# A change to a kernel

A Trainium2 kernel in raw Bass. Each change is traced through the code before it is run; then its result is given, and at the end why.

## The inputs

From the reference program:

~~~python
D_MODEL = 1024
BATCH = 1
SEQ = 256
DEPTH = 2
N_MIXERS = 2
N_A_LAYERS = (DEPTH + N_MIXERS - 1) // N_MIXERS
N_B_LAYERS = DEPTH // N_MIXERS
ATTN_HEAD_DIM = 128
ATTN_HEADS = D_MODEL // ATTN_HEAD_DIM
MOBA_BLOCK = 256
MOBA_TOPK = 3
Q_CHUNK = 128
ROPE_THETA = 10000.0
SSM_EXPAND = 2
SSM_D_INNER = SSM_EXPAND * D_MODEL
SSM_HEAD_DIM = 64
SSM_HEADS = SSM_D_INNER // SSM_HEAD_DIM
SSM_GROUPS = 8
SSM_HEADS_PER_GROUP = SSM_HEADS // SSM_GROUPS
SSM_STATE = 128
SSM_CONV = 4
SSM_CHUNK = 128
SSM_CONV_DIM = SSM_D_INNER + 2 * SSM_GROUPS * SSM_STATE
SSM_IN_DIM = SSM_D_INNER + SSM_CONV_DIM + SSM_HEADS
D_FF = 2816
EPS = 1e-6
DEPTH_2 = 1
HG_HEADS = 8
HG_DK = 128
HG_DV = D_MODEL // HG_HEADS
HG_CHUNK = 64
RET_HEADS = 8
RET_DV = D_MODEL // RET_HEADS
RET_DK = RET_DV // 2
RET_CHUNK = 128
ROPE_BASE = 10000.0
HG_Q = HG_HEADS * HG_DK
HG_V = HG_HEADS * HG_DV
RET_Q = RET_HEADS * RET_DK
RET_V = RET_HEADS * RET_DV
D_IN = sum(SPLITS)
_drawn_inputs = setup_inputs
def setup_inputs(seed=0):
    out = dict(first_inputs(seed))
    for name, value in second_inputs(seed + 1).items():
        if name != "x":
            out[name + "_2"] = value
    return out
def setup_inputs(seed=0):
    import zlib
    import numpy as np
    out = dict(_drawn_inputs(seed))
    spreads = {}
    factors = {'attn_q_norm': 4.641,
     'attn_k_norm': 5.414,
     'ssm_conv_b': 3.041,
     'norm_g_2': 6.492,
     'b_ada_2': 6.115,
     'hg_lb_logits_2': 8.0,
     'hg_norm_g_2': 8.0,
     'ret_norm_g_2': 8.0}
    for name, (base, spread) in spreads.items():
        noise = np.random.default_rng([zlib.crc32(name.encode()), seed]).standard_normal(out[name].shape)
        drawn = base * np.exp(spread * noise) if base else spread * noise
        out[name] = __import__('jax').numpy.asarray(drawn.astype(out[name].dtype))
    for name, factor in factors.items():
        out[name] = (out[name] * factor).astype(out[name].dtype)
    return out
~~~

## The kernel

This version passes the check below. Parts that the changes do not touch are left out, as marked.

~~~python
from contextlib import ExitStack
import numpy as np
import concourse.bass as bass
from concourse import mybir
F32 = mybir.dt.float32
R32 = mybir.dt.float32r
I32 = mybir.dt.int32
U32 = mybir.dt.uint32
ALU = mybir.AluOpType
ACT = mybir.ActivationFunctionType
X_AXIS = mybir.AxisListType.X
P = 128
SEQ = 256
TT = SEQ // P
# ... lines 15 to 35 left out
HG_C = 64
LEVELS = 6
RH = 8
RDK = 64
RHALF = RDK // 2
SLOTS = 3
BUSY_BEFORE_X, BUSY_AFTER_X = 10, 4
BUSY_BEFORE_XN = 14
UNIT = 4 * 512
PARTS = 2
TWO_PI_HI = 6.28125
TWO_PI_MID = float(np.round((2 * np.pi - TWO_PI_HI) * 2 ** 20) / 2 ** 20)
TWO_PI_LO = float(2 * np.pi - TWO_PI_HI - TWO_PI_MID)
ROUND = 1.5 * 2.0 ** 23
def first_constants():
    i = np.arange(P)
    ident = np.eye(P)
    causal = np.where(i[None, :] <= i[:, None], 0.0, MASKED)
    runsum = (i[:, None] <= i[None, :]) * 1.0
    freq = np.broadcast_to(10000.0 ** (-np.arange(HALF) / HALF), (P, HALF))
    head = i[:, None]
    group_of_head = (head // HPG == np.arange(GROUPS)) * 1.0
    head_in_group = (head % HPG == np.arange(HPG)) * 1.0
    return np.concatenate([ident, causal, causal.T, runsum, np.ones((P, P)), freq, group_of_head, head_in_group],
                          1).astype(np.float32)
FIRST = {"ident": (0, P), "causal": (P, P), "causal_t": (2 * P, P), "runsum": (3 * P, P), "ones": (4 * P, P),
         "freq": (5 * P, HALF), "group_of_head": (5 * P + HALF, GROUPS), "head_in_group": (5 * P + HALF + GROUPS, HPG)}
FIRST_W = 5 * P + HALF + GROUPS + HPG
def second_constants():
    i = np.arange(P)
    s, t = i[:, None], i[None, :]
    own = i[:, None] // HG_C * HG_C + np.arange(HG_C)[None, :]
    masks = [s == own]
    for level in range(1, LEVELS + 1):
        b, h = 2 ** level, 2 ** (level - 1)
        masks.append((s // b == own // b) & (s % b < h) & (own % b >= h))
    masks = np.concatenate([m * 1.0 for m in masks], 1)
    gamma = np.log(1.0 - 2.0 ** (-5.0 - np.arange(RH)))
    rel = t - s
    decay = np.concatenate([np.where(rel >= 0, np.exp(g * np.maximum(rel, 0)), 0.0) * RDK ** -0.5 for g in gamma], 1)
    xi = np.concatenate([np.exp(gamma[2 * j + (i[:, None] >= RDK)] * (t + 1.0)) for j in range(RH // 2)], 1)
    zeta = np.exp(gamma[None, :] * (P - 1.0 - i[:, None])) * RDK ** -0.5
    inv = 1.0 / (10000.0 ** np.linspace(0.0, 1.0, RHALF))
    ang = np.arange(SEQ)[:, None] * inv.astype(np.float32).astype(np.float64)[None, :]
    cos = np.cos(ang).reshape(TT, P, RHALF).transpose(1, 0, 2).reshape(P, TT * RHALF)
    sin = np.sin(ang).reshape(TT, P, RHALF).transpose(1, 0, 2).reshape(P, TT * RHALF)
    keep = np.broadcast_to((np.arange(SEQ) % HG_C != 0) * 1.0, (P, SEQ))
    return np.concatenate([masks, decay, xi, zeta, cos, sin, keep], 1).astype(np.float32)
SECOND, _at = {}, 0
for _name, _w in (("levels", (LEVELS + 1) * HG_C), ("decay", RH * P), ("xi", RH // 2 * P), ("zeta", RH),
                  ("cos", TT * RHALF), ("sin", TT * RHALF), ("keep", SEQ)):
    SECOND[_name] = (_at, _w)
    _at += _w
SECOND_W = _at
ROWS, _at = {}, 0
for _name, _n in (("ffn1_norm", 16), ("mix_norm", 16), ("ffn2_norm", 16), ("norm_g_2", 8), ("ssm_norm", 16),
                  ("ssm_conv_b", 32), ("c_2", 8), ("hg_lb_logits_2", 16)):
    ROWS[_name] = (_at, _n)
    _at += _n
assert _at == P
STAGES = [("ffn1_0", 3 * NFC), ("qkv", 12), ("wo", 4), ("ffn2_0", 3 * NFC), ("ffn1_1", 3 * NFC), ("ssm_xbc", 10),
          ("ssm_dt", 1), ("ssm_xbc_last", 6), ("ssm_z", 8), ("ssm_out", 8), ("ffn2_1", 3 * NFC), ("in2", 36),
          ("out2", 4)]
FFNS = ("ffn1_0", "ffn2_0", "ffn1_1", "ffn2_1")
FIRST_UNIT, UNITS = {}, 0
for _name, _n in STAGES:
    FIRST_UNIT[_name] = UNITS
    UNITS += _n
def place(unit, step=0, per=0):
    return unit + per * step, unit % SLOTS, unit // SLOTS + per // SLOTS * step
def build(nc, w, out):
    with ExitStack() as ctx:
        sems = {}
        def sem(name):
            if name not in sems:
                sems[name] = ctx.enter_context(nc.semaphore(name))
            return sems[name]
        counts = {}
        def in_order(engine, name):
            def order(*instructions):
                for i in instructions:
                    i.then_inc(sem(name), 1)
# ... lines 118 to 124 stand in the diff
            assert offset + size <= nc.sbuf_usable_end, (name, offset + size - nc.sbuf_usable_end)
            return t, offset + -(-size // 64) * 64
        def keep(name, shape, dt=F32):
            t, top[0] = at(top[0], name, shape, dt)
            return t
        def region(start):
            end = [start]
            def take(name, shape, dt=F32):
                t, end[0] = at(end[0], name, shape, dt)
                return t
            return take, end
        x = keep("x", [P, TT, D])
        hT = keep("hT", [P, KD, 2, SEQ], R32)
        hT_hi, hT_lo = hT[:, :, 0, :], hT[:, :, 1, :]
        raw = keep("raw", [P, SLOTS, UNIT])
        w_hi = keep("w_hi", [P, SLOTS, UNIT], R32)
        w_lo = keep("w_lo", [P, SLOTS, UNIT], R32)
        ffn_tiles = top[0]
        silu_g = keep("silu_g", [P, 2, SEQ])
        hid = keep("hid", [P, 2, SEQ])
        last_hidT_hi, _ = at(ffn_tiles, "last_hidT_hi", [P, 2, SEQ], R32)
        last_hidT_lo, _ = at(ffn_tiles + 4 * TT * FC, "last_hidT_lo", [P, 2, SEQ], R32)
        rstd_diag, _ = at(top[0], "rstd_diag", [P, TT, P])
        hidT_hi = keep("hidT_hi", [P, 2, SEQ], R32)
        hidT_lo = keep("hidT_lo", [P, 2, SEQ], R32)
        const1 = keep("const1", [P, FIRST_W])
        cols = keep("cols", [P, P])
        taps = keep("taps", [P, P])
        sumsq = keep("sumsq", [P, 2, TT])
        meansq = keep("meansq", [P, TT])
# ... lines 155 to 168 stand in the diff
            return const1[:, a:a + n]
        ident, ones = c1("ident"), c1("ones")
        def col(name, n, count=1):
            a = ROWS[name][0] + n
            return cols[:, a:a + count]
        start, start_end = region(WORK + 8192)
        rows_in = start("rows_in", [P, P])
        taps_in = start("taps_in", [P, P])
        pos_i = start("pos_i", [P, TT], I32)
        pos_f = start("pos_f", [P, TT])
        angle = start("angle", [P, 2, TT, HALF])
        turns = start("turns", [P, 2, TT, HALF])
        trig = start("trig", [P, 2, TT, HALF])
        norm, _ = region(WORK)
        xn = norm("xn", [P, TT, D])
        SEEN = (slice(0, P), slice(P, 3 * P))
        r, r_end = region(WORK)
        oT_hi = (r("oT_hi", [P, 4, SEQ], R32), hT_hi[:, 4:8, :])
        oT_lo = (r("oT_lo", [P, 4, SEQ], R32), hT_lo[:, 4:8, :])
        r, r_end = region(WORK + 8192)
        late_start = (nc.sbuf_usable_end - 6 * 1024) // 64 * 64
        rope_c = {}
        late, _ = region(late_start)
        for name in ("q", "k"):
            for part in ("cos", "sin"):
                rope_c[name, part] = late(f"{name}_{part}", [P, TT, 2, HALF])
        gains = late("qk_gains", [P, 2, HD])
        qk = r("qk", [P, TT, 2 * D])
        v_sb = r("v_sb", [P, TT, D])
        qk_sq = r("qk_sq", [P, TT, 512])
        qk_ss = r("qk_ss", [P, TT, 2 * HEADS])
        qk_ms = r("qk_ms", [P, TT, 2 * HEADS])
        qk_rstd = r("qk_rstd", [P, TT, 2 * HEADS])
        rope_a = r("rope_a", [P, TT, 4, HD])
        rope_b = r("rope_b", [P, TT, 4, HD])
        qkT = r("qkT", [P, 2, 2, SEQ])
        prob = r("prob", [P, 2, 3 * P])
        probT = r("probT", [P, 2, 3 * P])
        top_s = r("top_s", [P, HEADS, TT])
        bias_s = r("bias_s", [P, HEADS, TT])
        sum_s = r("sum_s", [P, HEADS, TT])
        inv_s = r("inv_s", [P, HEADS, TT])
        assert max(r_end[0], start_end[0]) <= late_start
        r, r_end = region(WORK)
        conv = r("conv", [P, 2, 4, SEQ])
        r, r_end = region(WORK)
        cum_late = r("cum_late", [P, 2 * HPG, SEQ])
        z = r("z", [P, TT, DI])
        y = r("y", [P, TT, DI])
        r2, r2_end = region(r_end[0])
        xs = r("xs", [P, TT, DI])
        bcT = r("bcT", [P, 2 * GROUPS, SEQ])
        yT_hi = r2("yT_hi", [P, KI, SEQ], R32)
        yT_lo = r2("yT_lo", [P, KI, SEQ], R32)
        r2, r2_end = region(r_end[0])
        xT = r("xT", [P, 2, 4, SEQ])
        xdt = r2("xdt", [P, 2, HPG, SP])
        x_skip = r2("x_skip", [P, 2, HPG, SP])
        cross = r2("cross", [P, 2, HPG, P])
        head_rows, _ = at(r2_end[0] - 4 * SEQ, "head_rows", [P, SEQ])
        per_head = {n: r(n, [P, SH]) for n in ("dt_bias", "a_rate", "d_skip", "rest")}
        per_token = {n: r(n, [P, TT, SH]) for n in ("dt_raw", "dt_exp", "dt_a", "dt_b", "dt_s", "dt_p", "dt", "a_dt",
                                                    "a_sum")}
        cum_early = r("cum_early", [P, 2 * HPG, SEQ])
        cum_dram = nc.dram_tensor("cum_rows", [SH, SEQ], F32, kind="Internal")
        y_ss = r("y_ss", [P, TT, GROUPS])
        y_ms = r("y_ms", [P, TT, GROUPS])
        y_rstd = r("y_rstd", [P, TT, GROUPS])
        assert r2_end[0] <= r_end[0]
        second = {}
        r, r_end = region(WORK)
        for zone in ("exp", "pair", "query", "key", "sum", "value", "ret_qk", "ret_v", "out_gate"):
            second[zone] = r_end[0]
            r_end[0] += 8192
        second["att"] = ffn_tiles
        def zoned(zone, name, shape, dt=F32, offset=0):
            return at(second[zone] + offset, name, shape, dt)[0]
        ada_in = zoned("pair", "ada_in", [P, 2, 3 * D])
        ada = zoned("sum", "ada", [P, 3 * D], offset=12 * D)
        h_tmp = zoned("pair", "h_tmp", [P, KD, SEQ])
# ... lines 249 to 399 left out
        def norm_pool(pool, n):
# ... lines 401 to 405 left out
            pool.tensor_tensor(rstd[:, :], meansq[:, :], neg_half[:, 0:TT], ALU.pow).then_inc(sem("rstd"), 1)
        def rstd_diag_pool(pool):
            pool.wait_ge(sem("const1_in"), 32)
            for t in range(TT):
                pool.tensor_scalar(rstd_diag[:, t, :], ident, rstd[:, t:t + 1], 1.0, ALU.mult, ALU.mult)\
                    .then_inc(sem("rstd_diag"), 1)
            pool.tensor_scalar(half_rstd[:, :], rstd[:, :], 0.5, 0.0, ALU.mult, ALU.add)\
                .then_inc(sem("rstd_diag"), 1)
# ... lines 414 to 434 left out
        def norm_pe(pe, n, deferred, xn_before=0):
            for k in range(KD):
                for t in range(TT):
                    if k % 4 == 0:
                        if not deferred:
                            pe.wait_ge(sem(f"xn_{t}"), xn_before + k // 4 + 1)
                        elif n:
                            pe.wait_ge(sem("x_added"), 4 * (n - 1) + 2 * (k // 4) + t + 1)
                        else:
                            pe.wait_ge(sem("x_in"), 16 * TT)
                    m = pe.transpose(psum[:, turned_x_bank(n, k), (k % 2) * SEQ + t * P:(k % 2) * SEQ + (t + 1) * P],
                                     (x if deferred else xn)[:, t, k * P:(k + 1) * P], ident)
                m.then_inc(sem("xT"), 1)
        GATE_BANKS, UP_BANKS, RSTD_BANK = (0, 1), (2, 3), 5
        def ffn_sp(sp, f, names, layer):
            u0 = FIRST_UNIT[f]
            gate, up, down = (w[n][layer] for n in names)
            gate = gate.rearrange("(k p) n -> p k n", p=P)
            up = up.rearrange("(k p) n -> p k n", p=P)
            down = down.rearrange("(c k p) n -> p c k n", k=2, p=P)
            def columns(u, src, c, step=0, per=0):
                dst = raw[:, u % SLOTS, :].rearrange("p (k n) -> p k n", k=KD)
                cs = bass.ds(c * FC, FC)
                load_unit(sp, u, [(dst[:, k:k + 4, :], src[:, k:k + 4, cs]) for k in (0, 4)], step, per)
            def first_gate():
                dst = raw[:, 0, :].rearrange("p (k n) -> p k n", k=KD)
                for k in range(0, KD, 2):
                    sp.dma_start(dst[:, k:k + 2, :], gate[:, k:k + 2, 0:FC])\
                      .then_inc(sem("first_in" if k < 4 else "landed_0"), 16)
            def down_rows(u, c, step=0, per=0):
                dst = raw[:, u % SLOTS, :].rearrange("p (k n) -> p k n", k=2)
                rows = down[:, bass.ds(c, 1), :, :].rearrange("p c k n -> p (c k) n")
                load_unit(sp, u, [(dst[:, k:k + 1, :], rows[:, k:k + 1, :]) for k in range(2)], step, per)
            if u0:
                columns(u0, gate, 0)
            else:
                first_gate()
            columns(u0 + 1, up, 0)
            columns(u0 + 2, gate, 1)
            down_rows(u0 + 3, 0)
            columns(u0 + 4, up, 1)
            with sp.Fori(2, NFC - 1) as c:
                columns(u0 + 5, gate, c, c - 2, 3)
                down_rows(u0 + 6, c - 1, c - 2, 3)
                columns(u0 + 7, up, c, c - 2, 3)
            columns(u0 + 3 * NFC - 4, gate, NFC - 1)
            columns(u0 + 3 * NFC - 3, up, NFC - 1)
            down_rows(u0 + 3 * NFC - 2, NFC - 2)
            down_rows(u0 + 3 * NFC - 1, NFC - 1)
        def ffn_pe(pe, f, n, before_last=None):
            u0, done = FIRST_UNIT[f], NFC * FFNS.index(f)
            def columns(u, banks, step=0, per=0, ready=False, half_way=None):
                n_, slot, _ = place(u, step, per)
                if u:
                    pe.wait_ge(sem("lo_ready"), n_ + 1)
                hi, lo = (part[:, slot, :].rearrange("p (k n) -> p k n", k=KD) for part in (w_hi, w_lo))
                for k in range(KD):
                    if half_way and k == KD // 2:
                        half_way()
                    if u == 0 and k < 6:
                        pe.wait_ge(sem("first_lo"), k // 2 + 1)
                    elif u == 0:
                        pe.wait_ge(sem("lo_ready"), 1)
                    if ready:
                        pe.wait_ge(sem("hT"), KD * n + k + 1)
                    for i in range(2):
                        both = psum[:, banks[i], :].rearrange("p (s n) -> p s n", s=2)
                        a, b = (part[:, k, i * P:(i + 1) * P] for part in (hi, lo))
                        if k:
                            pe.matmul(both[:, 0, :], b, hT_hi[:, k, :], start=False, stop=False, skip_group_check=True)
                        m = pe.matmul(both, a, hT[:, k, :, :], start=k == 0, stop=k == KD - 1, skip_group_check=True)
                        if k == 0:
                            pe.matmul(both[:, 0, :], b, hT_hi[:, k, :], start=False, stop=False, skip_group_check=True)
                m.then_inc(sem("unit_used"), 1)
            def gate(u, c, step=0, per=0):
                pe.wait_ge(sem("ffn_read"), 2 * (done + c) - 1)
                columns(u, GATE_BANKS, step, per)
            def up(u, c, step=0, per=0):
                pe.wait_ge(sem("ffn_read"), 2 * (done + c))
                columns(u, UP_BANKS, step, per)
# ... lines 515 to 521 stand in the diff
                pe.wait_ge(sem("lo_ready"), n_ + 1)
                pe.wait_ge(sem("ffn_hidT"), done + c + 1)
                hi, lo = (part[:, slot, :].rearrange("p (k n) -> p k n", k=2) for part in (w_hi, w_lo))
                for k in range(2):
                    for t in range(TT):
                        a, b = hidT_hi[:, k, t * P:(t + 1) * P], hidT_lo[:, k, t * P:(t + 1) * P]
                        for h in range(2):
                            to, cs = psum[:, 4 + 2 * t + h, :], slice(512 * h, 512 * h + 512)
                            pe.matmul(to, a, hi[:, k, cs], start=first and k == 0, stop=False)
                            pe.matmul(to, a, lo[:, k, cs], start=False, stop=False)
                            m = pe.matmul(to, b, hi[:, k, cs], start=False, stop=False)
                m.then_inc(sem("unit_used"), 1)
            def last_down(u, c):
                hi, lo = (part[:, u % SLOTS, :].rearrange("p (k n) -> p k n", k=2) for part in (w_hi, w_lo))
                pe.wait_ge(sem("lo_ready"), u + 1)
                pe.wait_ge(sem("ffn_hidT"), done + c + 1)
                for h in range(2):
                    cs = slice(512 * h, 512 * h + 512)
                    for t in range(TT):
                        for k in range(2):
                            to = psum[:, 4 + 2 * t + h, :]
                            a, b = last_hidT_hi[:, k, t * P:(t + 1) * P], last_hidT_lo[:, k, t * P:(t + 1) * P]
                            pe.matmul(to, a, hi[:, k, cs], start=False, stop=False)
                            pe.matmul(to, a, lo[:, k, cs], start=False, stop=False)
                            m = pe.matmul(to, b, hi[:, k, cs], start=False, stop=k == 1)
                        m.then_inc(sem("unit_used" if h and t else "down_part"), 1)
            columns(u0, GATE_BANKS, ready=True)
            columns(u0 + 1, UP_BANKS, half_way=row_of_rstd)
            gate(u0 + 2, 1)
            down(u0 + 3, 0, first=True)
            up(u0 + 4, 1)
            with pe.Fori(2, NFC - 1) as c:
                gate(u0 + 5, c, c - 2, 3)
                down(u0 + 6, c - 1, c - 2, 3)
                up(u0 + 7, c, c - 2, 3)
            gate(u0 + 3 * NFC - 4, NFC - 1)
            up(u0 + 3 * NFC - 3, NFC - 1)
            down(u0 + 3 * NFC - 2, NFC - 2)
            pe.wait_ge(sem("ffn_read"), 2 * (done + NFC))
            if before_last:
                before_last(pe)
            last_down(u0 + 3 * NFC - 1, NFC - 1)
        def ffn_act(act, f, n):
            u0, done = FIRST_UNIT[f], NFC * FFNS.index(f)
            def gate_part(u, c, step=0, per=0):
                act.wait_ge(sem("unit_used"), place(u, step, per)[0] + 1)
                act.wait_ge(sem("ffn_hid"), done + c)
                b = GATE_BANKS[0]
                act.activation(silu_g[:, :, :], psum[:, b:b + 2, SEQ:2 * SEQ], ACT.Copy).then_inc(sem("ffn_part"), 1)
            def up_part(u, c, step=0, per=0):
                act.wait_ge(sem("unit_used"), place(u, step, per)[0] + 1)
                act.wait_ge(sem("ffn_hidT"), done + c)
                b = UP_BANKS[0]
                act.activation(hid[:, :, :], psum[:, b:b + 2, SEQ:2 * SEQ], ACT.Copy).then_inc(sem("ffn_part"), 1)
            def silu(c):
                act.wait_ge(sem("gate_scaled"), done + c + 1)
                act.activation(silu_g[:, :, :], silu_g[:, :, :], ACT.Silu).then_inc(sem("ffn_silu"), 1)
            def hidden_hi(c, to=hidT_hi):
                act.wait_ge(sem("ffn_hid"), done + c + 1)
                act.activation(to[:, :, :], hid[:, :, :], ACT.Copy).then_inc(sem("ffn_hidT_hi"), 1)
            gate_part(u0, 0)
            split_hi(act, u0 + SLOTS)
            up_part(u0 + 1, 0)
            silu(0)
            hidden_hi(0)
            split_hi(act, u0 + 1 + SLOTS)
            gate_part(u0 + 2, 1)
            split_hi(act, u0 + 2 + SLOTS)
            silu(1)
            split_hi(act, u0 + 3 + SLOTS)
            up_part(u0 + 4, 1)
            hidden_hi(1)
            split_hi(act, u0 + 4 + SLOTS)
            with act.Fori(2, NFC - 1) as c:
                gate_part(u0 + 5, c, c - 2, 3)
                split_hi(act, u0 + 5 + SLOTS, c - 2, 3)
                silu(c)
                split_hi(act, u0 + 6 + SLOTS, c - 2, 3)
                up_part(u0 + 7, c, c - 2, 3)
                hidden_hi(c)
# ... lines 602 to 609 left out
        def ffn_dve(dve, f, before_last=None, with_ada=False):
# ... lines 611 to 623 left out
                dve.tensor_tensor(hid[:, :, :], psum[:, b:b + 2, 0:SEQ], hid[:, :, :], ALU.add)\
                   .then_inc(sem("ffn_read"), 1)
            def times_gate(c):
                dve.wait_ge(sem("ffn_read"), 2 * (done + c) + 2)
                dve.wait_ge(sem("ffn_silu"), done + c + 1)
                dve.tensor_tensor(hid[:, :, :], hid[:, :, :], silu_g[:, :, :], ALU.mult).then_inc(sem("ffn_hid"), 1)
            def hidden_lo(c, hi=hidT_hi, lo=hidT_lo):
                dve.wait_ge(sem("ffn_hidT_hi"), done + c + 1)
                dve.tensor_tensor(lo[:, :, :], hid[:, :, :], hi[:, :, :].bitcast(F32), ALU.subtract)\
                   .then_inc(sem("ffn_hidT"), 1)
            gate_sum(0)
            split_lo(dve, u0 + SLOTS)
            dve.wait_ge(sem("rstd_turned"), FFNS.index(f) + 1)
            in_order(dve, "vector_order")(dve.tensor_copy(rstd_row[:, :], psum[:, RSTD_BANK, 0:SEQ]))
            gate_scale(0)
            up_sum(0)
            times_gate(0)
            hidden_lo(0)
            split_lo(dve, u0 + 1 + SLOTS)
            gate_sum(1)
            gate_scale(1)
            split_lo(dve, u0 + 2 + SLOTS)
            split_lo(dve, u0 + 3 + SLOTS)
            up_sum(1)
            times_gate(1)
            hidden_lo(1)
            split_lo(dve, u0 + 4 + SLOTS)
            if with_ada:
                for c in range(2, NFC - 1):
                    k, u = c - 2, u0 + 5 + SLOTS + 3 * (c - 2)
                    gate_sum(c)
                    gate_scale(c)
                    ada_dve(dve, k, 0)
                    split_lo(dve, u)
                    ada_dve(dve, k, 1)
                    split_lo(dve, u + 1)
                    ada_dve(dve, k, 2)
                    up_sum(c)
                    times_gate(c)
                    hidden_lo(c)
                    split_lo(dve, u + 2)
            else:
                with dve.Fori(2, NFC - 1) as c:
                    gate_sum(c)
                    gate_scale(c)
                    split_lo(dve, u0 + 5 + SLOTS, c - 2, 3)
                    split_lo(dve, u0 + 6 + SLOTS, c - 2, 3)
                    up_sum(c)
                    times_gate(c)
                    hidden_lo(c)
                    split_lo(dve, u0 + 7 + SLOTS, c - 2, 3)
            gate_sum(NFC - 1)
            gate_scale(NFC - 1)
            dve.wait_ge(sem("rstd_diag"), (TT + 1) * (FFNS.index(f) + 1))
            split_lo(dve, u0 + 3 * NFC - 4 + SLOTS)
            up_sum(NFC - 1)
            times_gate(NFC - 1)
            hidden_lo(NFC - 1, last_hidT_hi, last_hidT_lo)
            split_lo(dve, u0 + 3 * NFC - 3 + SLOTS)
            if before_last:
                before_last(dve)
            for h in range(2):
                cs = slice(512 * h, 512 * h + 512)
                for t in range(TT):
                    if h and t:
                        dve.wait_ge(sem("unit_used"), u0 + 3 * NFC)
                    else:
                        dve.wait_ge(sem("down_part"), 3 * FFNS.index(f) + 2 * h + t + 1)
                    dve.scalar_tensor_tensor(x[:, t, cs], psum[:, 4 + 2 * t + h, :], half_rstd[:, t:t + 1], x[:, t, cs],
                                             ALU.mult, ALU.add).then_inc(sem("x_added"), 1)
        def start_sp(sp):
            for t in range(TT):
                sp.dma_start(x[:, t, :], w["x"][0, t * P:(t + 1) * P, :]).then_inc(sem("x_in"), 16)
        def load_rows(engine, names, landed):
            for name in names:
                a, n = ROWS[name]
                engine.dma_start(rows_in[a:a + n, :], w[name].rearrange("l (r c) -> (l r) c", c=P))\
                      .then_inc(sem(landed), 16)
        def start_act_loads(act):
            act.dma_start(const1[:, 0:P], w["first_constants"][:, 0:P]).then_inc(sem("const1_in"), 16)
# ... lines 704 to 711 stand in the diff
            load_rows(pool, list(ROWS)[1:], "rows_in")
            pool.dma_start(taps_in[:, :], w["ssm_conv_w"][0].rearrange("t (r c) -> (t r) c", c=P))\
                .then_inc(sem("rows_in"), 16)
            pool.dma_start(pos_i[:, :], w["positions"][0].rearrange("(t p) -> p t", p=P),
                           allow_slow_non_contiguous=True).then_inc(sem("pos_in"), 16)
            pool.dma_start(gains[:, 0, :], w["attn_q_norm"][0].partition_broadcast(P)).then_inc(sem("pos_in"), 16)
            pool.dma_start(gains[:, 1, :], w["attn_k_norm"][0].partition_broadcast(P)).then_inc(sem("pos_in"), 16)
        def angles_pool(pool):
            order = in_order(pool, "gpsimd_order")
            pool.wait_ge(sem("pos_in"), 64)
            order(pool.tensor_copy(pos_f[:, :], pos_i[:, :]))
            order(*(pool.tensor_scalar(angle[:, a, t, :], c1("freq"), pos_f[:, t:t + 1], 1.0, ALU.mult, ALU.mult)
                    for a in range(2) for t in range(TT)))
            order(pool.tensor_scalar(turns[:, 0, :, :], angle[:, 0, :, :], 1 / (2 * np.pi), 0.0, ALU.mult, ALU.add),
                  pool.tensor_scalar(turns[:, 1, :, :], angle[:, 1, :, :], 1 / (2 * np.pi), 0.25, ALU.mult, ALU.add))
            order(pool.tensor_scalar(turns[:, :, :, :], turns[:, :, :, :], ROUND, None, ALU.add))
            order(pool.tensor_scalar(turns[:, :, :, :], turns[:, :, :, :], ROUND, None, ALU.subtract))
            for part in (TWO_PI_HI, TWO_PI_MID, TWO_PI_LO):
                order(pool.tensor_scalar(trig[:, :, :, :], turns[:, :, :, :], -part, 0.0, ALU.mult, ALU.add))
                order(pool.tensor_tensor(angle[:, :, :, :], trig[:, :, :, :], angle[:, :, :, :], ALU.add))
            order(pool.tensor_scalar(angle[:, 1, :, :], angle[:, 1, :, :], np.pi / 2, 0.0, ALU.add, ALU.add))
            limit = 3.1415925
            order(pool.tensor_scalar(angle[:, :, :, :], angle[:, :, :, :], -limit, None, ALU.max))
            pool.tensor_scalar(angle[:, :, :, :], angle[:, :, :, :], limit, None, ALU.min)\
                .then_inc(sem("angles"), 1)
        ADA_PIECES = 3
        def ada_pool(pool):
            src = w["w_ada_2"][0].rearrange("(k p) n -> p k n", p=P)
            order = in_order(pool, "gpsimd_order")
            order(pool.memset(ada[:, :], 0.0))
            pool.dma_start(ada[0:1, :], w["b_ada_2"]).then_inc(sem("b_ada_in"), 16)
            for k in range(KD):
                if k >= 2:
                    pool.wait_ge(sem("ada"), ADA_PIECES * (k - 1))
                pool.dma_start(ada_in[:, k % 2, :], src[:, k, :]).then_inc(sem(f"ada_in_{k % 2}"), 16)
        def ada_dve(dve, k, piece):
            if k == 0:
                dve.wait_ge(sem("silu_c"), 1)
                dve.wait_ge(sem("b_ada_in"), 16)
            else:
                dve.wait_ge(sem("ada"), ADA_PIECES * (k - 1) + piece + 1)
            dve.wait_ge(sem(f"ada_in_{k % 2}"), 16 * (k // 2 + 1))
            cs = slice(D * piece, D * (piece + 1))
            dve.scalar_tensor_tensor(ada[:, cs], ada_in[:, k % 2, cs], silu_c[:, k:k + 1], ada[:, cs],
                                     ALU.mult, ALU.add).then_inc(sem("ada"), 1)
        def keep_busy(pe, count):
            for _ in range(count):
                pe.matmul(psum[:, 0, :], hidT_lo[:, 0, 0:P], hidT_lo[:, :, :], start=True, stop=True)
        def start_pe(pe):
            pe.wait_ge(sem("zeros"), 1)
            keep_busy(pe, BUSY_BEFORE_X)
            pe.wait_ge(sem("const1_in"), 32)
            n = ROWS["ffn1_norm"][1]
            pe.transpose(psum[:, 5, 0:n], rows_in[0:n, :], ident[0:n, 0:n]).then_inc(sem("rows_turned"), 1)
            norm_pe(pe, 0, True)
            keep_busy(pe, BUSY_AFTER_X)
        def other_vectors_pe(pe):
            pe.wait_ge(sem("rows_in"), 16 * len(ROWS))
            pe.wait_ge(sem("cols"), 1)
            pe.transpose(psum[:, 3, 0:P], rows_in[:, :], ident)
            pe.transpose(psum[:, 3, P:2 * P], taps_in[:, :], ident).then_inc(sem("rows_turned"), 1)
        def other_vectors_dve(dve):
            n = ROWS["ffn1_norm"][1]
            dve.wait_ge(sem("rows_turned"), 2)
            dve.tensor_copy(cols[:, n:P], psum[:, 3, n:P]).then_inc(sem("cols"), 1)
            dve.tensor_copy(taps[:, :], psum[:, 3, P:2 * P]).then_inc(sem("cols"), 1)
        def start_act(act):
            start_act_loads(act)
            act.wait_ge(sem("const1_in"), 32)
            act.activation(table_use[:, :], ident[:, 0:1], ACT.Copy)
            act.wait_ge(sem("cols"), 1)
            def first_hi(k):
                cs = slice(k * UNIT // 4, (k + 1) * UNIT // 4)
                act.activation(w_hi[:, 0, cs], raw[:, 0, cs], ACT.Copy).then_inc(sem("first_hi" if k < 3 else "hi_ready"), 1)
            hT_hi_tiles(act, 0, ("ffn1_norm", 0), (0, 1))
            act.wait_ge(sem("first_in"), 16 * PARTS)
            first_hi(0)
            first_hi(1)
            hT_hi_tiles(act, 0, ("ffn1_norm", 0), (2, 3))
            act.wait_ge(sem("landed_0"), 16 * PARTS)
# ... lines 792 to 837 left out
        def gate2_pe(pe):
            pe.wait_ge(sem("ada"), ADA_PIECES * KD)
            for h in range(2):
                m = pe.matmul(psum[:, h, :], ones, ada[:, 2 * D + 512 * h:2 * D + 512 * (h + 1)],
# ... lines 842 to 848 left out
        def mod_pe(pe):
            for j in range(2 * KD):
                m = pe.matmul(psum[:, 3, j:j + MOD_WIDTH], ada[:, j * P:(j + 1) * P], ones[:, 0:MOD_WIDTH],
# ... lines 852 to 948 left out
        def attn_act(act):
# ... lines 950 to 952 left out
            for i in range(12):
# ... lines 954 to 972 left out
                if i == FIRST_SLOT - 1:
                    act.activation(table_use[:, :], ident[:, 0:1], ACT.Exp)
# ... lines 975 to 1013 left out
        def attn_pool(pool):
            norm_pool(pool, 1)
            for c in range(ROPED):
                cs = slice(4 * c, 4 * c + 4)
                pool.wait_ge(sem("qk_ms"), c + 1)
                pool.tensor_tensor(qk_rstd[:, :, cs], qk_ms[:, :, cs],
                                   neg_half[:, 0:8].rearrange("p (t h) -> p t h", t=TT), ALU.pow)\
# ... lines 1021 to 1144 left out
        def ssm_pe(pe):
# ... lines 1146 to 1163 left out
            for c in range(CHUNKS):
# ... lines 1165 to 1173 left out
                if c == SUMS_CHUNK:
# ... lines 1175 to 1178 left out
                    pe.matmul(psum[:, 7, 2 * SH:3 * SH], ones, per_token["a_dt"][:, 0, :], start=True, stop=True)
# ... lines 1180 to 1397 left out
        def ssm_pool(pool):
# ... lines 1399 to 1410 left out
            def group_rstd(q):
# ... lines 1412 to 1414 left out
                pool.tensor_tensor(y_rstd[:, :, gs], y_ms[:, :, gs],
                                   neg_half[:, 0:4].rearrange("p (t g) -> p t g", t=TT), ALU.pow)\
# ... lines 1417 to 1881 left out
        def second_pool(pool):
# ... lines 1883 to 1944 left out
            for t in range(TT):
# ... lines 1946 to 1948 left out
                pool.tensor_tensor(rstd[:, ts], meansq[:, ts], neg_half[:, ts], ALU.pow).then_inc(sem("rstd"), 1)
        def across_tokens(row):
            return row.unsqueeze(1).broadcast_to([P, TT, row.shape[1]])
        def head_rstd_pool(pool, a):
# ... lines 1953 to 1955 left out
            pool.tensor_tensor(head_rstd[:, a, :], head_ms[:, a, :], neg_half[:, 0:TT * HEADS], ALU.pow)\
                .then_inc(sem("head_rstd"), 1)
        def second_dve(dve):
# ... lines 1959 to 2002 left out
            for half in range(2):
                dve.wait_ge(sem("hg_log"), half + 1)
                for h in range(4 * half, 4 * half + 4):
                    dve.tensor_tensor_scan(hg_b[:, h, :], c2("keep"), hg_b[:, h, :], 0.0, ALU.mult, ALU.add)\
# ... lines 2007 to 2225 left out
~~~

## The check

Each version is built for the chip and then run in the instruction-level simulator with its race detector on. The run must end, and the outputs must be finite and agree with the reference within bounds. A version can fail by a data race, a semaphore race, a deadlock, NaN or inf, wrong values, a read of memory that it has not written, or a refusal by the build. The simulator fills memory that was never written with NaN and refuses most reads of bytes that still belong to an earlier tile.

## Change 1, to the kernel above

~~~diff
--- before.py
+++ after.py
@@ -118,7 +118,7 @@
                 counts[name] = counts.get(name, 0) + len(instructions)
                 engine.wait_ge(sem(name), counts[name])
             return order
-        top = [-(-nc.sbuf_base // 64) * 64]
+        top = [-(-nc.sbuf_base // 512) * 512]
         def at(offset, name, shape, dt=F32):
             t = nc.alloc_sbuf_tensor_at(name, shape, dt, offset=offset)
             size = int(np.prod(shape[1:])) * 4
@@ -155,14 +155,13 @@
         rstd = keep("rstd", [P, TT])
         half_rstd = keep("half_rstd", [P, TT])
         rstd_row = keep("rstd_row", [P, SEQ])
-        row_ones = keep("row_ones", [P, P])
         neg_half = keep("neg_half", [P, 2 * SH])
         gate2 = keep("gate2", [P, D])
         mod_cols = keep("mod_cols", [P, 16])
         gain2 = keep("gain2", [P, KD])
         silu_c = keep("silu_c", [P, KD])
         table_use = keep("table_use", [P, 1])
-        WORK = top[0]
+        WORK = -(-top[0] // 512) * 512
         psum = ctx.enter_context(nc.psum_tensor("psum", [P, 8, 512], F32))
         def c1(name):
             a, n = FIRST[name]
@@ -515,7 +514,7 @@
             def row_of_rstd():
                 pe.wait_ge(sem("rstd_diag"), (TT + 1) * FFNS.index(f) + TT)
                 for t in range(TT):
-                    m = pe.matmul(psum[:, RSTD_BANK, t * P:(t + 1) * P], row_ones[:, :], rstd_diag[:, t, :], start=True, stop=True)
+                    m = pe.matmul(psum[:, RSTD_BANK, t * P:(t + 1) * P], ones, rstd_diag[:, t, :], start=True, stop=True)
                 m.then_inc(sem("rstd_turned"), 1)
             def down(u, c, step=0, per=0, first=False):
                 n_, slot, _ = place(u, step, per)
@@ -704,8 +703,7 @@
             load_rows(act, ["ffn1_norm"], "const1_in")
         def start_pool(pool):
             pool.memset(neg_half[:, :], -0.5).then_inc(sem("neg_half"), 1)
-            pool.memset(row_ones[:, :], 1.0).then_inc(sem("neg_half"), 1)
-            pool.wait_ge(sem("neg_half"), 2)
+            pool.wait_ge(sem("neg_half"), 1)
         def late_loads_pool(pool):
             pool.wait_ge(sem("landed_2"), 16 * PARTS)
             pool.dma_start(const1[:, P:FIRST_W], w["first_constants"][:, P:FIRST_W]).then_inc(sem("pos_in"), 16)
~~~

### Trace

1. Hunks in order.
 - `top` starts at `nc.sbuf_base` rounded up to 512 instead of 64, so every kept tile shifts.
 - `row_ones` (P × P, 512 bytes per partition) is removed, and `WORK` is rounded up to 512.
 - `row_of_rstd` uses `ones`, a slice of `const1`, as its stationary operand; output stays in PSUM bank 5.
 - `start_pool` drops the `row_ones` memset, and its wait on `neg_half` goes from 2 to 1.

2. Does the space still fit? The kept tiles through `table_use` sum to 116800 bytes with `row_ones`, 116288 without. 116288 is 227·512 + 64, so the new `WORK` is up512(base) + 116736 against up64(base) + 116800 before. The shift is between -64 and +384 bytes.
 The SSM region adds 40960 + 32768 + 8192 + 512 + 2304 + 8192 + 192 = 93120 bytes above `WORK`. By the usual dimensions it ends near 209856 + up512(base). The Trainium skill's SBUF page gives about 208 KiB usable, or 212992, which leaves roughly 3 KiB less the base. The base is not printed, so the total stays open by that amount, but a shift of at most 384 bytes is unlikely to cross the limit.

3. Does the move break an alias? `last_hidT_hi` and `second["att"]` start at `ffn_tiles`, `last_hidT_lo` at `ffn_tiles + 4 * TT * FC`; `rstd_diag` starts at `top[0]`, where `hidT_hi` follows. All move together. Regions start at `WORK` or `WORK + 8192` and move together too. Only `late_start` is absolute. The attention region ends about 55936 bytes above `WORK`, far below it. No relative overlap among the tiles that move together changes, and the attention region stays clear of `late_start`.

4. Does the `neg_half` count agree? One memset now increments it by 1, and `pool.wait_ge(sem("neg_half"), 1)` matches. No other printed line waits on that name. The omitted ranges cannot be checked.

5. Is `ones` a legal operand? `ones` is `const1[:, 4P:5P]`, F32, [128,128] in SBUF; `rstd_diag[:, t, :]` is F32 [128,128]. Shape and dtype equal those of `row_ones`, and the numbers would be 1.0 once loaded. The values are right in principle, so what remains is when they arrive.

6. Who writes `const1[:, 4P:5P]`? `start_act_loads` writes `const1[:, 0:P]` only, which is `ident`, with `const1_in`. Columns P to FIRST_W come from `late_loads_pool`: `pool.dma_start(const1[:, P:FIRST_W], ...).then_inc(sem("pos_in"), 16)`, issued after `pool.wait_ge(sem("landed_2"), 16 * PARTS)`, that is, `landed_2` at 32. The old `row_ones` came from a Pool memset whose wait preceded the rest of `start_pool`'s successors, without any DMA.

7. What does PE wait for before the first read? For f = "ffn1_0", index 0, `columns(u0 + 1, UP_BANKS, half_way=row_of_rstd)` calls it at k = 4 of unit 1. PE has then met `zeros`, `const1_in` at 32, `x_in`, `hT`, `first_lo` and `lo_ready` up to 2. Inside, it waits `rstd_diag` at 3·0 + 2 = 2. None of these is `pos_in`.
 `lo_ready` at 2 covers units 0 and 1; unit 2, on which the late load is gated, is consumed after this point by `gate(u0 + 2, 1)`.

8. Could `rstd_diag` carry the order indirectly? `rstd_diag_pool` waits `const1_in` at 32 and reads `rstd` and `ident`. The printed wait on `pos_in` is in `angles_pool`, at 64. If Pool ran `angles_pool` before `rstd_diag_pool`, the order would exist; the Pool call order is left out. Even if `late_loads_pool` came first on Pool, issuing a DMA is not its completion: the Trainium skill's DMA page says data has landed only once the full semaphore increment has arrived. No printed wait puts `pos_in` ahead of this matmul.

9. Does `other_vectors_pe` help? It waits `rows_in` at 128, not `pos_in`, and it needs the later row loads. Those are separate DMAs, and on PE this wait comes only after the first `row_of_rstd`, as `before_last`, so it gives that read no order.

10. Later trips: ffn2_0, ffn1_1 and ffn2_1 read `ones` long after attention, which uses the angles built behind `pos_in` at 64. Only the first FFN is exposed.

11. Weighing: PE's read of `ones` in the first FFN and the DMA write of `const1[:, P:FIRST_W]` have no printed order. Whether the read comes early and meets unwritten NaN, or late and meets 1.0, depends on timing; the missing order holds in both cases. Space and the semaphore count rank far below. The forecast is a data race on `const1`, with an unwritten read or NaN as the alternative face of the same fault.

Verdict before the run: it fails with a data race (chance of passing: 5 in 100).

### Result

The version read memory that it had not written, or went out of bounds.

~~~text
RuntimeError: Attempt to read data for sbuf tensor const1_61 (id: 18) accessed memory that's uninitialized
~~~

## Trying a fix

Steps 6 to 8 found it. The uninitialized bytes of `const1_61` (id 18) are `ones`, read by `row_of_rstd` before the `pos_in` DMA lands. PE needs all 64 of `pos_in`, since four DMAs share it; waiting there leaves the loads and their other counts alone.

~~~diff
--- before.py
+++ after.py
@@ -513,4 +513,5 @@
                 columns(u, UP_BANKS, step, per)
             def row_of_rstd():
+                pe.wait_ge(sem("pos_in"), 64)
                 pe.wait_ge(sem("rstd_diag"), (TT + 1) * FFNS.index(f) + TT)
                 for t in range(TT):
~~~

The wait orders the whole constant load before every `row_of_rstd` read, and 64 is the printed total of four increments of 16. Space and the other counts do not change. The new risk is a deadlock: `late_loads_pool` waits for `landed_2` at 32, the first fill of slot 2, which needs no PE work. Only a left-out Pool call order that puts these loads behind the first FFN would close a cycle, and that is unlikely. Chance of passing: 87 in 100.

The patched version passed the check.

The run confirms that waiting for `pos_in` at 64 removes the unwritten read without a deadlock; the patched version was not run on a chip. The patch cures the fault and keeps the change whole. Because four DMAs share `pos_in`, the first `row_of_rstd` also waits for `pos_i` and both `gains` loads, which it does not read. That filling slot 2 "needs no PE work" was a guess, since `load_unit` is left out. No other printed place needs mending.

## Why change 1 failed

The check's description decides the case: a version can fail by a read of memory that it has not written, and here the matmul in `row_of_rstd` reads `ones` before anything has written it. Before the change, `row_ones` was filled by a Pool memset that `pool.wait_ge(sem("neg_half"), 2)` completed, and `rstd_diag` likely passed that on to PE, as the Pool call order is left out. A chip would be exposed too: the Trainium skill's architecture page calls unsynchronised access to the same memory a real hazard, and stale bytes would corrupt `rstd_row` (not run).

The trace in hindsight. Steps 6 to 8 found the right read and the missing wait. Step 11 went wrong in rank: it put "a data race on `const1`" first and left the unwritten read as the "alternative face of the same fault".

It assumed that nothing favoured either order. Yet step 6 had quoted the `landed_2` gate and step 7 had noted that unit 2 is consumed later. Put together, the load is issued only after a third unit has landed, while PE's own weight waits need just units 0 and 1. That load must then also complete. An early read was therefore the likelier order, though not certain from the printed lines.

Step 10's "Only the first FFN is exposed" rests on an order through the angles that it does not trace to PE. In the patched version PE's own wait in the first FFN supplies that order for its later reads.

To carry over. When a change replaces a locally set constant by a slice of a loaded table, find the DMA that fills that slice, what gates its issue, and whether the first reader is ordered after its completion, by its own wait on the semaphore or through another engine that waited. If the gate needs more progress than the reader does, expect an unwritten read before a reported race.
